# A change to a kernel

A Trainium2 kernel in raw Bass for eight cores. Each change is traced through the code before it is run; then its result is given, and at the end why.

## The inputs

From the reference program:

~~~python
D_MODEL = 2048
BATCH = 4
SEQ = 2048
DEPTH = 1
DEC_BATCH = 4
DEC_SEQ = 8192
N_MEM = 256
D_MIX = D_MODEL
EPS = 1e-6
SSD_WIDTH = D_MIX // 2
SSD_HEAD_DIM = 64
SSD_HEADS = SSD_WIDTH // SSD_HEAD_DIM
SSD_GROUPS = 2
SSD_STATE = 128
SSD_CHUNK = 128
D_CONV = 5
CONV_CH = SSD_WIDTH + 2 * SSD_GROUPS * SSD_STATE
DT_MIN = 1e-3
DT_MAX = 1e-1
ATT_WIDTH = D_MIX // 4
ATT_HEAD_DIM = 64
ATT_HEADS = ATT_WIDTH // ATT_HEAD_DIM
ATT_KV_HEADS = 2
WINDOW = 128
BLOCK = 128
MEM_WIDTH = D_MIX - SSD_WIDTH - ATT_WIDTH
MEM_HEADS = 4
MEM_HEAD_DIM = MEM_WIDTH // MEM_HEADS
IN_SIZES = (CONV_CH, SSD_WIDTH, 2 * SSD_HEADS,
            ATT_HEADS * ATT_HEAD_DIM, ATT_KV_HEADS * ATT_HEAD_DIM, ATT_KV_HEADS * ATT_HEAD_DIM, ATT_WIDTH,
            MEM_WIDTH, MEM_WIDTH)
D_IN = sum(IN_SIZES)
def setup_inputs(seed: int = 0) -> dict:
    key = jax.random.key(seed)
    ks = jax.random.split(key, 24)
    f32 = jnp.float32
    def nrm(k, shape, scale):
        return jax.random.normal(k, shape, f32) * scale
    u = jax.random.uniform(ks[8], (DEPTH, 2, SSD_HEADS), f32)
    dt0 = jnp.exp(u * (math.log(DT_MAX) - math.log(DT_MIN)) + math.log(DT_MIN))
    return {
        'x_prompt': nrm(ks[0], (BATCH, SEQ, D_MODEL), 1.0),
        'x_sample': nrm(ks[1], (DEC_BATCH, DEC_SEQ, D_MODEL), 1.0),
        'mem_prompt': nrm(ks[2], (BATCH, N_MEM, D_MODEL), 1.0),
        'mem_sample': nrm(ks[3], (DEC_BATCH, N_MEM, D_MODEL), 1.0),
        'norm_g': 1.0 + nrm(ks[4], (DEPTH, D_MODEL), 0.02),
        'w_in': nrm(ks[5], (DEPTH, D_MODEL, D_IN), D_MODEL ** -0.5),
        'conv_w': nrm(ks[6], (DEPTH, D_CONV, CONV_CH), D_CONV ** -0.5),
        'conv_b': nrm(ks[7], (DEPTH, CONV_CH), 0.02),
        'dt_bias': dt0 + jnp.log(-jnp.expm1(-dt0)),
        'a_log': jnp.log(jax.random.uniform(ks[9], (DEPTH, 2, SSD_HEADS), f32, minval=1.0, maxval=16.0)),
        'd_skip': 1.0 + nrm(ks[10], (DEPTH, SSD_HEADS), 0.02),
        'ssd_norm_g': 1.0 + nrm(ks[11], (DEPTH, SSD_WIDTH), 0.02),
        'q_norm_g': 1.0 + nrm(ks[12], (DEPTH, ATT_HEAD_DIM), 0.02),
        'k_norm_g': 1.0 + nrm(ks[13], (DEPTH, ATT_HEAD_DIM), 0.02),
        'sink': nrm(ks[14], (DEPTH, ATT_HEADS), 0.5),
        'mem_norm_g': 1.0 + nrm(ks[15], (DEPTH, D_MODEL), 0.02),
        'w_mem_kv': nrm(ks[16], (DEPTH, D_MODEL, 2 * MEM_WIDTH), D_MODEL ** -0.5),
        'mq_norm_g': 1.0 + nrm(ks[17], (DEPTH, MEM_HEAD_DIM), 0.02),
        'mk_norm_g': 1.0 + nrm(ks[18], (DEPTH, MEM_HEAD_DIM), 0.02),
        'w_out': nrm(ks[19], (DEPTH, D_MIX, D_MODEL), D_MIX ** -0.5),
    }
~~~

## The kernel

This version passes the check below. Parts that the changes do not touch are left out, as marked.

~~~python
import numpy as np
from contextlib import ExitStack
import concourse.bass as bass
import concourse.mybir as mybir
from concourse.bass_utils import run_bass_kernel_spmd
F32 = mybir.dt.float32
BF16 = mybir.dt.bfloat16
AF = mybir.ActivationFunctionType
ALU = mybir.AluOpType
AX = mybir.AxisListType
D = 2048
KC = 16
NMEM = 256
EPS = 1e-6
XF, XB, XW, XS, BT, BC, SB, REC = 0, 1024, 2048, 3072, 4096, 4352, 4864, 5888
HALF_TOK, HALF_OUT, HALF_MEM, HALVES = 0, 13, 21, 25
GROUP_HALVES = {"kv": (0,), "q": (1, 2), "mq": (3, 4)}
# ... lines 18 to 27 left out
class Sig:
# ... lines 29 to 38 left out
    def at(self, *event):
        if self.counting:
            return self.sem, self.value.get(event, 0)
        return self.sem, self.value[event]
# ... lines 43 to 63 left out
    def tensor_tensor(self, *a, **k):
        return self
    def scalar_tensor_tensor(self, *a, **k):
        return self
# ... lines 68 to 81 left out
    def wait_ge(self, *a, **k):
        return self
    def then_inc(self, *a, **k):
        return self
def build_program(segs):
# ... lines 87 to 94 left out
    xs = [din(f"x{i}", [T, D]) for i, (T, H) in enumerate(segs)]
    mems = [din(f"mem{i}", [NMEM, D]) for i in range(nseg)]
    w_feat = din("w_feat", [12, 128, KC, 128])
    w_big = din("w_big", [HALVES, 128, 4096])
    w_dt = din("w_dt", [128, KC, 32])
    g_norm = din("g_norm", [128, KC])
    g_ssd = din("g_ssd", [128, 8])
    g_mem = din("g_mem", [128, KC])
# ... lines 103 to 114 left out
    ys = [nc.dram_tensor(f"y{i}", [H, D], F32, kind="ExternalOutput").ap() for i, (T, H) in enumerate(segs)]
    wb = nc.dram_tensor("wb", [HALVES, 128, 4096], BF16, kind="Internal").ap()
    hn_st = nc.dram_tensor("hn_st", [n_own + nseg, 128, KC, 128], BF16, kind="Internal").ap()
    ck_st = nc.dram_tensor("ck_st", [n_own, 128, REC], BF16, kind="Internal").ap()
    dt_st = nc.dram_tensor("dt_st", [n_own, 128, 96], F32, kind="Internal").ap()
    with ExitStack() as es:
        def sb(name, shape, dt, stack=es):
            return stack.enter_context(nc.sbuf_tensor(name, list(shape), dt))
# ... lines 123 to 125 left out
        def sig(name, by=1):
            s = Sig(es.enter_context(nc.semaphore(name)), by)
            sigs.append(s)
            return s
        def bank(name):
            s = Bank(es.enter_context(nc.semaphore(name)))
            sigs.append(s)
# ... lines 133 to 145 left out
        with ExitStack() as sweep_a:
            cmat_f = sb("cmat_f", [128, 3, 128], F32, sweep_a)
            wf = sb("wf", [128, 12, KC, 128], BF16, sweep_a)
            hnT = sb("hnT", [128, 8, KC, 128], BF16, sweep_a)
            xin = sb("xin", [128, 2, D], F32, sweep_a)
# ... lines 151 to 158 left out
            hn = sb("hn", [128, D], BF16, sweep_a)
# ... lines 160 to 165 left out
            dend = sb("dend", [128, 4, 32], F32, sweep_a)
            onesf = sb("onesf", [128, 128], F32, sweep_a)
            wdt_f = bg_in[:, 0, 0:512].rearrange("p (k n) -> p k n", n=32)
            wdt = sb("wdt", [128, KC, 32], BF16, sweep_a)
            gn = sb("gn", [128, KC], F32, sweep_a)
            gs = sb("gs", [128, KC], F32, sweep_a)
            gm = sb("gm", [128, KC], F32, sweep_a)
            convw = sb("convw_s", [128, 12, 5], F32, sweep_a)
# ... lines 174 to 186 stand in the diff
        E = sb("E", [128, 16, 128], BF16)
        PT = sb("PT", [128, 2, 3, 512], BF16)
        PmT = sb("PmT", [128, 2, 512], BF16)
        CBm = sb("CBm", [128, 2, 2, 128], BF16)
        yo = sb("yo", [128, 512], F32)
        yg = sb("yg", [128, 1024], F32)
        oall = sb("oall", [128, D], BF16)
        S = sb("S", [128, 1024], F32)
# ... lines 195 to 199 left out
        sq = sb("sq", [128, 512], F32)
# ... lines 201 to 247 left out
        p_unit = sig("p_unit")
# ... lines 249 to 285 left out
        v_y = sig("v_y")
# ... lines 287 to 319 left out
        conv_no = {k: n for n, k in enumerate(sorted(conv_at, key=lambda k: (conv_at[k], feat_no[k])))}
        convs_of = {}
        for k_ in conv_no:
            convs_of.setdefault(conv_at[k_], []).append(k_)
# ... lines 324 to 326 left out
        for si_, ti_ in AT:
            last_ = max(conv_at[si_, ti_, cb_] for cb_ in feats_of(si_, ti_) if (si_, ti_, cb_) in conv_at)
            j_ = max(last_ + 1, free_from)
            for c_ in (3, 2, 1, 0):
                chunk_no[si_, 4 * ti_ + c_] = len(chunk_no)
                chunk_steps.setdefault(j_, []).append(("tr", si_, 4 * ti_ + c_))
                if 4 * ti_ + c_:
                    chunk_steps.setdefault(j_ + 2, []).append(("st", si_, 4 * ti_ + c_))
# ... lines 335 to 339 left out
        for (si_, ch_), n_ in chunk_no.items():
            if 0 < ch_ <= own[si_]:
                d_sb_before[n_], before_ = before_, n_
# ... lines 343 to 347 left out
        for q_ in range(n_quarters):
            prep_of.setdefault(prep_slots[q_ * len(prep_slots) // n_quarters], []).append(q_)
        def slot_a(j):
            if j < n_feat:
                si, ti, cb = feat_of[j]
                return AT.index((si, ti)), si, ti, cb
# ... lines 354 to 356 left out
        BTL = [(si, ti) for si in range(nseg) for ti in range(own_tiles[si])]
        CH = [(si, ch) for si in range(nseg) for ch in range(own[si])]
        ob_of = {k: n for n, k in enumerate(CH)}
        def keys_of(si, ch):
            NB = segs[si][0] // 128
            return [kb for kb in (ch - 1, ch, ch + 1) if 0 <= kb < NB]
        def kv_no(si, blk):
            return own_base[si] + si + blk
# ... lines 365 to 370 stand in the diff
            if t >= 0 and (t + 1 == len(BTL) or BTL[t + 1][0] != BTL[t][0]):
                kvs.append((BTL[t][0], own[BTL[t][0]]))
            kvs += nxt
            out += [[(("kv", 0),) + k for k in kvs[i:i + 2]] for i in range(0, len(kvs), 2)]
            out += [[(("q", 0),) + k] for k in nxt]
# ... lines 376 to 382 stand in the diff
        waiting = []
        def put_slot(units, steps):
            global_ntr = list(waiting)
            waiting.clear()
            for unit in units:
                plan_b.append(("unit", unit))
            for unit in global_ntr:
                plan_b.append(("ntr", unit))
            plan_b.extend(steps)
            for unit in units:
                if unit[0][0] in ("kv", "q", "mq", "mk"):
                    plan_b.append(("scale", unit))
                    waiting.append(unit)
        MEMB = [(si, mb) for si in range(nseg) for mb in range(2)]
# ... lines 397 to 417 stand in the diff
            put_slot(slot_, [])
        unit_no, group_no, group_key, group_last, group_first, half_no, load_no = {}, {}, [], {}, {}, {}, []
        norm_unit, ntr_no, res_no = {}, {}, {}
        for stage_ in plan_b:
            if stage_[0] == "unit":
                unit_ = stage_[1]
                unit_no[unit_] = len(unit_no)
                if not group_key or group_key[-1] != unit_[0]:
                    group_key.append(unit_[0])
                    group_first[len(group_key) - 1] = unit_
                group_no[unit_] = len(group_key) - 1
                group_last[len(group_key) - 1] = unit_
                if unit_[0][0] == "o":
                    res_no[unit_] = len(res_no)
                if unit_[0][0] in ("kv", "q", "mq", "mk"):
                    norm_unit[unit_] = len(norm_unit)
# ... lines 434 to 438 left out
        for g_, key_ in enumerate(group_key):
# ... lines 440 to 444 left out
        for ob_, (si_, ch_) in enumerate(CH):
            kbs_ = keys_of(si_, ch_)
            uses_ = [("cb",)] + [("s", 0, kb) for kb in kbs_[:2]] + [("s", 0, kb) for kb in kbs_[2:]] + [("s", 1, kb) for kb in kbs_]
            uses_ += [("seg", hq) for hq in range(4)] + [("pv", 0), ("pv", 1), ("ms", 0), ("ms", 1), ("mpv", 0), ("mpv", 1)]
            uses_ += [("y", 0), ("off", 0, 0), ("off", 0, 1), ("y", 1), ("off", 1, 0), ("off", 1, 1), ("st", 0), ("st", 1)]
            for use_ in uses_:
                acc_of[(ob_,) + use_] = turn % 4
# ... lines 452 to 485 left out
        def sp_setup(e):
# ... lines 487 to 498 left out
            for t_, d_, n_ in ((dtb_bc, dtb_d, "dtb"), (A_bc, alog_d, "alog"), (dskip_bc, dskip_d, "dskip"), (gq_bc, gq_d, "gq"),
                               (gk_bc, gk_d, "gk"), (esink, sink_d, "sink"), (gmq_bc, gmq_d, "gmq"), (gmk_bc, gmk_d, "gmk")):
                e.dma_start(out=t_[:], in_=d_.partition_broadcast(128)).then_inc(*d_const(n_))
# ... lines 502 to 518 left out
        def sp_chunk(e, kind, si, ch):
            n = chunk_no[si, ch]
            if kind == "tr" and ch < own[si]:
                ob, c, p = ob_of[si, ch], ch % 4, AT.index((si, ch // 4))
                e.wait_ge(*A[2 + conv_no[si, ch // 4, 11] % 2].at("cv", si, ch // 4, 11))
# ... lines 524 to 530 left out
            if kind == "st" and ch <= own[si]:
                e.wait_ge(*a_Sa.at(n))
                e.dma_start(out=ck_st[ob_of[si, ch - 1], :, SB:REC], in_=Sa_bf[:]).then_inc(*d_sb(n))
        def sp_sweep_a(e):
            sp_setup(e)
            for j in range(n_slots):
# ... lines 537 to 542 left out
                for step in chunk_steps.get(j - 1, []):
                    sp_chunk(e, *step)
                for q in prep_of.get(j, []):
# ... lines 546 to 548 left out
            for step in chunk_steps.get(n_slots - 1, []):
                sp_chunk(e, *step)
        def pe_norm(e, n):
            e.wait_ge(*a_hn.at(n))
            for h in range(2):
                e.wait_ge(*T[h].free_for("hn", n))
                for k in range(8 * h, 8 * h + 8):
                    ins = e.transpose(out=pv[:, k, :], in_=hn[:, k * 128:(k + 1) * 128], identity=identb)
                ins.then_inc(*p_hnT(n, h))
        def pe_feat(e, j):
# ... lines 559 to 566 left out
            s0 = p % 2 * 4
            n = 1 if halo_only(si, ti, cb) else 4
            for k in range(KC):
                ins = e.matmul(psA[j % 2][:, 0:n * 128].rearrange("p (s n) -> p s n", n=128), lhsT=wf[:, cb, k, :], rhs=hnT[:, s0:s0 + n, k, :],
                               start=k == 0, stop=k == KC - 1)
            ins.then_inc(*p_feat(j))
        def pe_conv(e, si, ti, cb):
# ... lines 574 to 579 left out
            for k in range(5):
                ins = e.matmul(psA[2 + n % 2][:], lhsT=Dw[:, cb, k, :], rhs=u[:, j % 15, k:k + 512], start=k == 0, stop=k == 4)
            ins.then_inc(*p_conv(si, ti, cb))
        def pe_dt(e, p):
# ... lines 584 to 587 left out
            for i in range(4):
                for k in range(KC):
                    ins = e.matmul(pd[:, i, :], lhsT=hnT[:, p % 2 * 4 + i, k, :], rhs=wdt[:, k, :], start=k == 0, stop=k == KC - 1)
            ins.then_inc(*p_dt(p))
        def pe_cum(e, p):
# ... lines 593 to 595 left out
            for i in range(4):
                for j, lh in enumerate((Tf_f, Tb_f, onesf[:])):
                    ins = e.matmul(pc[:, i, j, :], lhsT=lh, rhs=dq[:, p % 3, i, 0, :], start=True, stop=True)
            ins.then_inc(*p_cum(p))
        def pe_chunk_a(e, kind, si, ch):
            n, p, c = chunk_no[si, ch], AT.index((si, ch // 4)), ch % 4
            if kind == "tr":
                e.wait_ge(*A[2 + conv_no[si, ch // 4, 9] % 2].at("cv", si, ch // 4, 9))
                for h, cbs, use in ((0, range(8), "x"), (1, range(8, 10), "bt")):
                    e.wait_ge(*T[h].free_for(use, n))
                    for cb in cbs:
                        ins = e.transpose(out=psT[:, cb * 128:(cb + 1) * 128], in_=cv[:, p % 2, cb, c * 128:(c + 1) * 128], identity=identb)
                    ins.then_inc(*p_ctr(n, h))
# ... lines 609 to 615 left out
        def pe_sweep_a(e):
# ... lines 617 to 620 left out
            for j in range(n_slots):
# ... lines 622 to 624 left out
                for key in convs_of.get(j, []):
# ... lines 626 to 632 left out
                for step in chunk_steps.get(j, []):
# ... lines 634 to 662 left out
        def act_conv(e, si, ti, cb):
            n, p = conv_no[si, ti, cb], AT.index((si, ti))
# ... lines 665 to 695 left out
        def act_chunk_a(e, kind, si, ch):
            n = chunk_no[si, ch]
# ... lines 698 to 707 left out
            elif ch <= own[si]:
                e.wait_ge(*Y[1].at("S", n))
                if d_sb_before.get(n) is not None:
                    e.wait_ge(*d_sb.at(d_sb_before[n]))
                e.activation(out=Sa_bf[:], in_=Sa[:], func=AF.Copy).then_inc(*a_Sa(n))
        def act_sweep_a(e):
# ... lines 714 to 720 left out
            for j in range(n_slots):
# ... lines 722 to 727 left out
                for key in convs_of.get(j, []):
# ... lines 729 to 735 left out
                for step in chunk_steps.get(j, []):
# ... lines 737 to 741 left out
        def dve_wf(e, cb):
            e.wait_ge(*d_wf[cb % 2].at(cb))
            e.tensor_tensor(out=wf[:, cb], in0=wf_stage(cb), in1=bc(gn[:], [128, KC, 128], 2), op=ALU.mult).then_inc(*v_wf(cb))
        def dve_Dw(e, cb):
            for k in range(5):
                ins = e.tensor_scalar_mul(out=Dw[:, cb, k, :], in0=cmat_f[:, 0, :], scalar1=convw[:, cb, k:k + 1])
            if cb == 11:
                ins.then_inc(*v_Dw())
        def dve_dt(e, p):
# ... lines 751 to 753 left out
            e.tensor_tensor(out=dtmp[:], in0=psY[:, 512:640].rearrange("p (c n) -> p c n", n=32), in1=bc(dtb_bc[:], [128, 4, 32], 1),
                            op=ALU.add).then_inc(*Y[1]("dt", p))
# ... lines 756 to 766 left out
        def dve_dts(e, p):
            if p < len(AT):
                e.wait_ge(*a_dt.at("dtv", p))
                e.tensor_tensor(out=dq[:, p % 3, :, 0, :], in0=dq[:, p % 3, :, 3, :], in1=bc(A_bc[:], [128, 4, 32], 1), op=ALU.mult).then_inc(*v_dt("a4", p))
            if p:
                e.wait_ge(*a_dt.at("end", p - 1))
                e.tensor_tensor(out=dq[:, (p - 1) % 3, :, 4, :], in0=dq[:, (p - 1) % 3, :, 3, :], in1=dend[:], op=ALU.mult).then_inc(*v_dt("wgt", p - 1))
        def dve_bg(e, q):
# ... lines 775 to 779 left out
            e.tensor_tensor(out=bg_out[:].rearrange("p (k n) -> p k n", n=width), in0=bg_in[:, q % 2, :].rearrange("p (k n) -> p k n", n=width),
                            in1=bc(gcol, [128, k, width], 2), op=ALU.mult).then_inc(*v_bg(q))
        def dve_chunk_a(e, kind, si, ch):
            n, p, c = chunk_no[si, ch], AT.index((si, ch // 4)), ch % 4
            if kind == "tr":
# ... lines 785 to 790 left out
                def scaled(out, by):
                    return e.tensor_tensor(out=heads64(out), in0=heads64(xtok[:]), in1=bc(by, [128, 16, 64], 2), op=ALU.mult)
                if ch:
# ... lines 794 to 796 left out
                if ch < own[si]:
# ... lines 798 to 803 left out
            else:
                opening = ch == segs[si][0] // 128 - 1
# ... lines 806 to 810 left out
                if not opening:
                    e.wait_ge(*a_dt.at("end", p))
                    e.tensor_tensor(out=heads64(Sa[:]), in0=heads64(Sa[:]), in1=bc(dq[:, p % 3, c, 2, 16:32], [128, 16, 64], 2), op=ALU.mult).then_inc(*v_Sa("mul", n))
                    e.wait_ge(*v_Sa.at("mul", n))
                for g in range(2):
                    gs_ = slice(g * 512, (g + 1) * 512)
                    e.wait_ge(*p_sta.at(n, g))
                    if opening:
                        e.tensor_copy(out=Sa[:, gs_], in_=psY[:, gs_]).then_inc(*Y[g]("S", n))
                    else:
                        e.tensor_tensor(out=Sa[:, gs_], in0=Sa[:, gs_], in1=psY[:, gs_], op=ALU.add).then_inc(*Y[g]("S", n))
        def dve_sweep_a(e):
# ... lines 823 to 825 left out
            e.tensor_tensor(out=wdt[:], in0=wdt_f, in1=bc(gn[:], [128, KC, 32], 2), op=ALU.mult).then_inc(*v_par("wdt"))
# ... lines 827 to 832 left out
            e.tensor_tensor(out=gq_bc[:], in0=gq_bc[:], in1=gk_bc[:], op=ALU.mult)
            e.tensor_tensor(out=gmq_bc[:], in0=gmq_bc[:], in1=gmk_bc[:], op=ALU.mult).then_inc(*v_par("gains"))
            e.wait_ge(*v_par.at("gains"))
            for j in range(n_slots):
# ... lines 837 to 851 left out
                for step in chunk_steps.get(j, []):
                    dve_chunk_a(e, *step)
                for q in prep_of.get(j, []):
                    dve_bg(e, q)
        def pool_norm(e, n):
# ... lines 857 to 860 left out
            e.tensor_scalar(out=r, in0=ssx[:, n % 2:n % 2 + 1], scalar1=1.0 / D, scalar2=EPS, op0=ALU.mult, op1=ALU.add).then_inc(*g_rx("mean", n))
# ... lines 862 to 885 left out
                p, si, ti, cb = slot_a(j)
                if j < n_feat and p + 1 < len(AT) and cb in (0, 2, 4, 6):
                    pool_norm(e, 4 * p + 4 + cb // 2)
                if j < n_feat:
                    pool_u(e, j)
        def unit_psum(u):
            b = unit_no[u] % 2
            return Y[b], psY[:, b * 512:(b + 1) * 512]
# ... lines 894 to 900 stand in the diff
            return rec[:, m % 2, 0:4096].bitcast(F32)
        def ntr_psum(u):
            b = ntr_no[u] % 2
            return T[b], psT[:, b * 1024:b * 1024 + 512]
        def score_split(ob):
            si, ch = CH[ob]
            uses = [(g, kb) for g in range(2) for kb in keys_of(si, ch)]
            return (uses[:2], uses[2:5], uses[5:]) if len(uses) == 6 else (uses[:2], uses[2:], [])
        def opening(ob):
            return CH[ob][1] == 0
        def closing(ob):
            return CH[ob][1] == own[CH[ob][0]] - 1
        def acc(ob, *use):
            return A[acc_of[(ob,) + use]], psA[acc_of[(ob,) + use]]
        def last_reader(n):
            for si in range(nseg):
                if n <= kv_no(si, own[si]):
                    return ob_of[si, min(n - kv_no(si, 0) + 1, own[si] - 1)]
        def kv_unit(si, blk):
            return ("kv", 0), si, blk
        def head_shape(u):
            return {"kv": (2, 64), "q": (8, 64), "mq": (4, 128), "mk": (4, 128)}[u[0][0]]
        def sp_group(e, g):
            if g < len(group_key):
                for i, h in enumerate(half_no[g]):
                    if h >= 4:
                        e.wait_ge(*p_unit.at(group_last[half_group[h - 4]]))
                    e.dma_start(out=wring[:, h % 4, :], in_=wb[halves_of(group_key[g])[i]]).then_inc(*d_w[h % 4](h))
        def sp_hn_back(e, ob):
            si, blk = CH[ob]
            e.dma_start(out=hnB[:, ob % 4], in_=hn_st[kv_no(si, blk)]).then_inc(*d_hn[ob % 4](ob))
        def sp_hn_beyond(e, si):
            e.dma_start(out=hnL[:], in_=hn_st[kv_no(si, own[si])]).then_inc(*d_hn[4](si))
        def sp_rec(e, ob):
            if ob < len(CH):
# ... lines 936 to 947 left out
        def sp_sweep_b(e):
# ... lines 949 to 957 left out
            e.dma_start(out=zs[:].rearrange("p a n -> p (a n)")[:, 0:6144].bitcast(F32).rearrange("p (a n) -> p a n", n=512), in_=alibi_d).then_inc(*d_alibi())
            for m, (si, mb) in enumerate(MEMB):
# ... lines 960 to 964 left out
                e.wait_ge(*a_hn.at("m", len(MEMB) - 2 + ob))
                sp_rec(e, ob)
            for stage in plan_b:
                if stage[0] == "unit":
                    u = stage[1]
                    g = group_no[u]
                    if u == group_first[g] and g:
                        sp_group(e, g + 1)
# ... lines 973 to 979 stand in the diff
                        e.wait_ge(*p_unit.at(u))
                        sp_hn_beyond(e, u[1] + 1)
                if stage[0] == "s1" and stage[1]:
                    sp_rec(e, stage[1] + 1)
            for s in d_y:
                e.wait_ge(*s.all())
        def pe_unit(e, u):
            (kind, i), si, blk = u
# ... lines 988 to 991 left out
            if kind in ("mk", "mv"):
                src = oT[:, MEMB.index((si, blk))]
                for h in range(2):
                    e.wait_ge(*T[h].at("hn", "m", MEMB.index((si, blk))))
            elif kind == "o":
                src = oT_of(unit_ob(u))
                for h in range(2):
                    e.wait_ge(*T[h].at("o", unit_ob(u)))
# ... lines 1000 to 1002 left out
            else:
                src = hnB[:, unit_ob(u) % 4]
                e.wait_ge(*d_hn[unit_ob(u) % 4].at(unit_ob(u)))
            Yb, psum = unit_psum(u)
            e.wait_ge(*Yb.free_for("unit", u))
            halves = half_no[g]
            for k in range(KC):
                if kind == "kv":
                    ins = e.matmul(psum[:, 0:256], lhsT=src[:, k, :], rhs=wring[:, halves[0] % 4, k * 256:(k + 1) * 256], start=k == 0, stop=k == KC - 1)
                else:
                    ins = e.matmul(psum, lhsT=src[:, k, :], rhs=wring[:, halves[k // 8] % 4, k % 8 * 512:(k % 8 + 1) * 512], start=k == 0, stop=k == KC - 1)
            ins.then_inc(*p_unit(u))
        def pe_ntr(e, u):
            n = norm_unit[u]
            e.wait_ge(*(v_qn.at(n) if u[0][0] in ("kv", "mk") else unit_psum(u)[0].at("unit", u)))
            Tb, psum = ntr_psum(u)
            e.wait_ge(*Tb.free_for("ntr", u))
            for i in range(1 if u[0][0] == "kv" else 4):
                ins = e.transpose(out=psum[:, i * 128:(i + 1) * 128], in_=qn[:, n % 2, i * 128:(i + 1) * 128], identity=identb)
            ins.then_inc(*p_ntr(u))
        def pe_memory(e, m):
            e.wait_ge(*a_hn.at("m", m))
            for h in range(2):
                e.wait_ge(*T[h].free_for("hn", "m", m))
                for k in range(8 * h, 8 * h + 8):
                    ins = e.transpose(out=pv[:, k, :], in_=oall[:, k * 128:(k + 1) * 128], identity=identb)
                ins.then_inc(*p_hnT("m", m, h))
        def pe_scores(e, ob, uses):
            si, ch = CH[ob]
            for g, kb in uses:
                Ab, psum = acc(ob, "s", g, kb)
                e.wait_ge(*ntr_psum(kv_unit(si, kb))[0].at("ntr", kv_unit(si, kb)))
                e.wait_ge(*Ab.free_for("PT", ob, g, kb))
                ks = slice(g * 64, (g + 1) * 64)
                e.matmul(psum[:], lhsT=kT[ks, kv_no(si, kb) % 12, :], rhs=qT[ks, ob % 8, :], start=True, stop=False)
                e.matmul(psum[:], lhsT=identb, rhs=alibi_b[:, (kb - ch + 1) * 2 + g, :], start=False, stop=True).then_inc(*p_s(ob, g, kb))
# ... lines 1039 to 1045 left out
        def pe_pv(e, ob, g):
            si, ch = CH[ob]
            kbs = keys_of(si, ch)
# ... lines 1049 to 1051 left out
            po = psum[:, 0:260].rearrange("p (h n) -> p h n", n=65)
            for r in range(4):
                for n, kb in enumerate(kbs):
                    ins = e.matmul(po[:, r, :], lhsT=PT[:, g, kb - ch + 1, r * 128:(r + 1) * 128], rhs=vaug[:, kv_no(si, kb) % 12, g, :],
                                   start=n == 0, stop=n == len(kbs) - 1)
            ins.then_inc(*p_pv(ob, g))
        def pe_ms(e, ob, mc):
            si, ch = CH[ob]
            Ab, psum = acc(ob, "ms", mc)
            e.wait_ge(*ntr_psum((("mq", 0), si, ch))[0].at("ntr", (("mq", 0), si, ch)))
            e.wait_ge(*Ab.free_for("Pm", ob, mc))
            for h in range(4):
                ins = e.matmul(psum[:, h * 128:(h + 1) * 128], lhsT=mkT[:, si, h, mc * 128:(mc + 1) * 128], rhs=mqT[:, ob % 6, h * 128:(h + 1) * 128],
                               start=True, stop=True)
            ins.then_inc(*p_ms(ob, mc))
        def pe_mpv(e, ob, hp):
            si, ch = CH[ob]
# ... lines 1069 to 1071 left out
            po = psum[:, 0:258].rearrange("p (h n) -> p h n", n=129)
            for hh in range(2):
                for mc in range(2):
                    h = 2 * hp + hh
                    ins = e.matmul(po[:, hh, :], lhsT=PmT[:, mc, h * 128:(h + 1) * 128], rhs=mvaug[:, si, mc, h, :], start=mc == 0, stop=mc == 1)
            ins.then_inc(*p_mpv(ob, hp))
        def pe_y(e, ob, g):
# ... lines 1079 to 1083 left out
            for h in range(8 * g, 8 * g + 8):
                out = psum[:, (h - 8 * g) * 64:(h - 8 * g + 1) * 64]
                e.matmul(out, lhsT=E[:, h, :], rhs=r[:, XF + h * 64:XF + (h + 1) * 64], start=False, stop=False)
                ins = e.matmul(out, lhsT=X[:, 1, h, :], rhs=r[:, XB + h * 64:XB + (h + 1) * 64], start=False, stop=h == 8 * g + 7)
            ins.then_inc(*p_y(ob, g))
# ... lines 1089 to 1103 left out
        def pe_otr(e, ob):
            e.wait_ge(*a_o.at(ob))
            e.wait_ge(*acc(ob, "mpv", 1)[0].at("mo", ob, 1))
            for h in range(2):
                e.wait_ge(*T[h].free_for("o", ob))
                for k in range(8 * h, 8 * h + 8):
                    ins = e.transpose(out=pv[:, k, :], in_=oall[:, k * 128:(k + 1) * 128], identity=identb)
                ins.then_inc(*p_otr(ob, h))
        def pe_step(e, step, ob):
            r = rec[:, ob % 2]
            if step == "s0":
# ... lines 1115 to 1117 left out
                for g in range(2):
                    ins = e.matmul(psum[:, g * 128:(g + 1) * 128], lhsT=r[:, BC + g * 128:BC + (g + 1) * 128],
                                   rhs=r[:, BC + (2 + g) * 128:BC + (3 + g) * 128], start=True, stop=True)
                ins.then_inc(*p_cb(ob))
                q = ("q", 0), CH[ob][0], CH[ob][1]
# ... lines 1123 to 1130 left out
            elif step == "s3":
# ... lines 1132 to 1134 left out
            elif step == "s4":
# ... lines 1136 to 1138 left out
            elif step == "s5":
# ... lines 1140 to 1144 left out
            elif step == "s7":
                pe_off(e, ob, 0, 1)
                pe_y(e, ob, 1)
            elif step == "s8":
# ... lines 1149 to 1152 left out
            elif step == "otr":
                pe_otr(e, ob)
        def pe_sweep_b(e):
# ... lines 1156 to 1159 left out
            for stage in plan_b:
                if stage[0] == "unit":
# ... lines 1162 to 1164 left out
                elif stage[0] == "x0":
                    for si, mb in MEMB:
                        e.wait_ge(*ntr_psum((("mk", 0), si, mb))[0].at("ntr", (("mk", 0), si, mb)))
                        e.wait_ge(*unit_psum((("mv", 0), si, mb))[0].at("unit", (("mv", 0), si, mb)))
                elif stage[0] in STEPS:
                    pe_step(e, *stage)
        def act_memory(e, m):
# ... lines 1172 to 1176 left out
            e.activation(out=oall[:], in_=xm(m), func=AF.Square, accum_out=ssx[:, m % 2:m % 2 + 1]).then_inc(*a_sq("m", m))
            e.wait_ge(*g_rx.at("m", m))
            e.activation(out=oall[:], in_=xm(m), func=AF.Identity, scale=rstdx[:, m % 2:m % 2 + 1]).then_inc(*a_hn("m", m))
            e.wait_ge(*p_hnT.at("m", m, 1))
            e.activation(out=oT[:, m, 8:16, :], in_=pv[:, 8:16, :], func=AF.Copy).then_inc(*T[1]("hn", "m", m))
        def sq_free(e, u):
            n = sq_users.index(u)
            if n:
                before = sq_users[n - 1]
                e.wait_ge(*(v_ss.at(norm_unit[before]) if before in norm_unit else unit_psum(before)[0].at("unit", before)))
        def act_unit(e, u):
            (kind, i), si, blk = u
            Yb, psum = unit_psum(u)
            if kind == "o":
                return
            e.wait_ge(*p_unit.at(u))
            if kind == "mv":
                e.activation(out=mvaug[:, si, blk, :, 0:128], in_=psum.rearrange("p (h d) -> p h d", d=128), func=AF.Copy).then_inc(*Yb("unit", u))
            elif kind == "z":
                sq_free(e, u)
                e.activation(out=sq[:], in_=psum, func=AF.Tanh, scale=0.5).then_inc(*a_th(u))
            else:
                n = norm_unit[u]
                sq_free(e, u)
                if kind == "kv":
# ... lines 1202 to 1204 left out
                    e.activation(out=sq[:, 0:128], in_=psum[:, 0:128], func=AF.Square).then_inc(*a_usq(n))
                else:
                    e.activation(out=sq[:], in_=psum, func=AF.Square).then_inc(*a_usq(n))
        def act_scores(e, ob, uses):
            si, ch = CH[ob]
            for g, kb in uses:
                Ab, psum = acc(ob, "s", g, kb)
                e.wait_ge(*p_s.at(ob, g, kb))
                if ob:
                    e.wait_ge(*p_pv.at(ob - 1, g))
                e.activation(out=PT[:, g, kb - ch + 1, :], in_=psum[:], func=AF.Exp, scale=0.125).then_inc(*Ab("PT", ob, g, kb))
# ... lines 1216 to 1221 left out
        def act_y2(e, ob, g):
            e.wait_ge(*v_y.at("g", ob, g))
# ... lines 1224 to 1226 left out
            e.activation(out=oall[:, g * 512:(g + 1) * 512], in_=yg[:, g * 512:(g + 1) * 512], func=AF.Square, accum_out=ss2[:, g:g + 1]).then_inc(*a_y2(ob, g))
        def act_on(e, ob):
# ... lines 1229 to 1231 left out
            for g in range(2):
                gs_ = slice(g * 512, (g + 1) * 512)
                ins = e.activation(out=oall[:, gs_], in_=yg[:, gs_], func=AF.Identity, scale=rs2[:, g:g + 1])
            ins.then_inc(*a_o(ob))
        def act_step(e, step, ob):
            if step == "s0":
# ... lines 1238 to 1244 left out
            elif step == "s3":
                act_seg(e, ob, 2)
                act_seg(e, ob, 3)
            elif step == "s4":
# ... lines 1249 to 1254 left out
            elif step == "s8":
                act_y2(e, ob, 0)
            elif step == "s9":
                act_y2(e, ob, 1)
                if not closing(ob):
                    e.wait_ge(*acc(ob, "st", 1)[0].at("S", ob, 1))
                    e.wait_ge(*p_off.at(ob, 1, 0))
                    e.activation(out=Sbf[:], in_=S[:], func=AF.Copy).then_inc(*a_Sbf(ob))
            elif step == "otr":
# ... lines 1264 to 1272 stand in the diff
            for m in range(len(MEMB)):
                act_memory(e, m)
            for stage in plan_b:
                if stage[0] == "unit":
                    act_unit(e, stage[1])
                elif stage[0] == "on":
                    act_on(e, stage[1])
                elif stage[0] in STEPS:
                    if stage[0] == "s0" and stage[1]:
                        act_on(e, stage[1] - 1)
                    act_step(e, *stage)
        def dve_unit(e, u):
            (kind, i), si, blk = u
            Yb, psum = unit_psum(u)
# ... lines 1287 to 1295 stand in the diff
                e.wait_ge(*d_res[n % 4].at(n))
                e.tensor_tensor(out=res[:, n % 4, :], in0=psum, in1=res[:, n % 4, :], op=ALU.add).then_inc(*Yb("unit", u))
            elif kind != "mv":
                n = norm_unit[u]
                nh, hd = head_shape(u)
                e.wait_ge(*a_usq.at(n))
                if n >= 2:
                    e.wait_ge(*g_rs.at("mean", n - 2))
                e.tensor_reduce(out=ssn[:, n % 2, 0:nh], in_=sq[:, 0:nh * hd].rearrange("p (h d) -> p h d", d=hd), axis=AX.X, op=ALU.add).then_inc(*v_ss(n))
        def dve_scale(e, u):
# ... lines 1306 to 1308 left out
            Yb, psum = unit_psum(u)
# ... lines 1310 to 1315 left out
            if kind in ("q", "mq"):
                e.tensor_tensor(out=out, in0=p3, in1=by, op=ALU.mult).then_inc(*Yb("unit", u))
                return
            mid, gain = (kt, gq_bc) if kind == "kv" else (yo, gmq_bc)
# ... lines 1320 to 1322 left out
            e.tensor_tensor(out=m3, in0=p3, in1=by, op=ALU.mult).then_inc(*Yb("unit", u))
            e.wait_ge(*Yb.at("unit", u))
            e.tensor_tensor(out=out, in0=m3, in1=bc(gain[:], [128, nh, hd], 1), op=ALU.mult).then_inc(*v_qn(n))
        def dve_ntr(e, u):
# ... lines 1327 to 1331 left out
            elif kind == "kv":
# ... lines 1333 to 1336 left out
            else:
                ob = unit_ob(u)
# ... lines 1339 to 1342 left out
        def dve_X(e, ob, d, half):
            if ob >= len(CH):
# ... lines 1345 to 1349 left out
            e.tensor_tensor(out=X[:, d, h0:h0 + 8, :], in0=bc(recf(ob)[:, d * 16 + h0:d * 16 + h0 + 8], [128, 8, 128], 2),
                            in1=bc((Tf_b, Tb_b)[d], [128, 8, 128], 1), op=ALU.mult).then_inc(*v_X(ob, d, half))
        def dve_M(e, ob, hq):
# ... lines 1353 to 1355 left out
            e.tensor_tensor(out=X[:, 1, hs, :], in0=E[:, hs, :], in1=bc(CBm[:, 1, hq // 2, :], [128, 4, 128], 1), op=ALU.mult).then_inc(*v_M("b", ob, hq))
            e.wait_ge(*v_M.at("b", ob, hq))
            e.tensor_tensor(out=E[:, hs, :], in0=E[:, hs, :], in1=bc(CBm[:, 0, hq // 2, :], [128, 4, 128], 1), op=ALU.mult).then_inc(*v_M(ob, hq))
        def dve_pv(e, ob, g):
            Ab, psum = acc(ob, "pv", g)
            po = psum[:, 0:260].rearrange("p (h n) -> p h n", n=65)
            dn = den[:, g]
            e.wait_ge(*p_pv.at(ob, g))
            e.tensor_tensor(out=dn, in0=po[:, :, 64], in1=esink[:, 4 * g:4 * g + 4], op=ALU.add).then_inc(*v_den("sum", ob, g))
            e.wait_ge(*v_den.at("sum", ob, g))
            e.reciprocal(out=dn, in_=dn).then_inc(*v_den("rec", ob, g))
            e.wait_ge(*v_den.at("rec", ob, g))
            if ob:
# ... lines 1369 to 1375 stand in the diff
            Ab, psum = acc(ob, "mpv", hp)
            po = psum[:, 0:258].rearrange("p (h n) -> p h n", n=129)
            dn = den[:, 2 + hp]
            e.wait_ge(*p_mpv.at(ob, hp))
            e.reciprocal(out=dn[:, 0:2], in_=po[:, :, 128]).then_inc(*v_den("m", ob, hp))
# ... lines 1381 to 1387 stand in the diff
            Ab, psum = acc(ob, "off", g, d)
            e.wait_ge(*p_off.at(ob, g, d))
            if d == 0 and (g or ob):
                e.wait_ge(*(v_y.at("g", ob, 0) if g else v_y.at("g", ob - 1, 1)))
            by = recf(ob)[:, 32 + 16 * d + 8 * g:32 + 16 * d + 8 * g + 8]
            out = psum if d else yo
            done = v_y("off", ob, g) if d else Ab("off", ob, g, d)
            e.tensor_tensor(out=heads64(out[:]), in0=heads64(psum[:]), in1=bc(by, [128, 8, 64], 2), op=ALU.mult).then_inc(*done)
        def dve_y(e, ob, g):
            Ab, psum = acc(ob, "y", g)
            e.wait_ge(*p_y.at(ob, g))
            e.wait_ge(*acc(ob, "off", g, 0)[0].at("off", ob, g, 0))
            e.tensor_tensor(out=yo[:], in0=yo[:], in1=psum[:], op=ALU.add).then_inc(*Ab("y", ob, g))
        def dve_gate(e, ob, g):
            gs_ = slice(g * 512, (g + 1) * 512)
            e.wait_ge(*acc(ob, "y", g)[0].at("y", ob, g))
            Ab, psum = acc(ob, "off", g, 1)
            e.wait_ge(*v_y.at("off", ob, g))
            e.tensor_tensor(out=yo[:], in0=yo[:], in1=psum[:], op=ALU.add).then_inc(*Ab("off", ob, g, 1))
# ... lines 1407 to 1413 stand in the diff
                cbp = psum[:, 0:256].rearrange("p (g n) -> p g n", n=128)
                if opening(ob):
                    if ob:
                        e.wait_ge(*p_off.at(ob - 1, 1, 0))
                    e.memset(Sbf[:], 0.0).then_inc(*v_S("zero", ob))
                e.wait_ge(*p_cb.at(ob))
                if ob:
                    e.wait_ge(*v_M.at(ob - 1, 3))
                e.tensor_tensor(out=CBm[:, 0, :, :], in0=cbp, in1=bc(Tf_b, [128, 2, 128], 1), op=ALU.mult)
                e.tensor_tensor(out=CBm[:, 1, :, :], in0=cbp, in1=bc(Tb_b, [128, 2, 128], 1), op=ALU.mult).then_inc(*Ab("CB", ob))
# ... lines 1424 to 1426 left out
            elif step == "s3":
# ... lines 1428 to 1430 left out
            elif step == "s4":
                dve_pv(e, ob, 1)
                dve_X(e, ob + 1, 0, 0)
            elif step == "s5":
# ... lines 1435 to 1437 left out
            elif step == "s6":
                dve_off(e, ob, 0, 0)
                dve_y(e, ob, 0)
                if not opening(ob):
                    e.wait_ge(*a_Sbf.at(ob - 1))
                    e.tensor_tensor(out=heads64(S[:]), in0=heads64(S[:]), in1=bc(recf(ob)[:, 64:80], [128, 16, 64], 2), op=ALU.mult).then_inc(*v_S("mul", ob))
            elif step == "s7":
# ... lines 1445 to 1447 left out
            elif step == "s8":
# ... lines 1449 to 1452 left out
            elif step == "s9":
# ... lines 1454 to 1457 left out
                for g in range(2):
                    Ab, psum = acc(ob, "st", g)
                    gs_ = slice(g * 512, (g + 1) * 512)
                    e.wait_ge(*p_st.at(ob, g))
                    if opening(ob):
                        e.tensor_copy(out=S[:, gs_], in_=psum[:]).then_inc(*Ab("S", ob, g))
                    else:
                        e.tensor_tensor(out=S[:, gs_], in0=S[:, gs_], in1=psum[:], op=ALU.add).then_inc(*Ab("S", ob, g))
                dve_X(e, ob + 1, 1, 1)
        def dve_sweep_b(e):
            wait_sweep_a(e)
            e.wait_ge(*d_alibi.at())
            e.tensor_copy(out=alibi_b[:], in_=zs[:].rearrange("p a n -> p (a n)")[:, 0:6144].bitcast(F32).rearrange("p (a n) -> p a n", n=512)).then_inc(*v_par("alibi"))
            for m in range(len(MEMB)):
                e.wait_ge(*p_hnT.at("m", m, 0))
                e.tensor_copy(out=oT[:, m, 0:8, :], in_=pv[:, 0:8, :]).then_inc(*T[0]("hn", "m", m))
            e.wait_ge(*v_par.at("alibi"))
            for stage in plan_b:
                if stage[0] == "unit":
# ... lines 1477 to 1481 left out
                elif stage[0] == "x0":
# ... lines 1483 to 1485 left out
                elif stage[0] in STEPS:
                    dve_step(e, *stage)
        def pool_memory(e, m):
# ... lines 1489 to 1492 left out
            e.tensor_scalar(out=r, in0=ssx[:, m % 2:m % 2 + 1], scalar1=1.0 / D, scalar2=EPS, op0=ALU.mult, op1=ALU.add).then_inc(*g_rx("m mean", m))
            e.wait_ge(*g_rx.at("m mean", m))
            e.tensor_tensor(out=r, in0=r, in1=mhalf[:, 0:1], op=ALU.pow).then_inc(*g_rx("m", m))
        def pool_unit(e, u):
            (kind, i), si, blk = u
            if kind == "o":
                n = res_no[u]
                e.wait_ge(*unit_psum(u)[0].at("unit", u))
                e.dma_start(out=ys[si][blk * 128:(blk + 1) * 128, i * 512:(i + 1) * 512], in_=res[:, n % 4, :]).then_inc(*d_y[n % 4](n))
            elif u in norm_unit:
# ... lines 1503 to 1506 left out
                if n >= 2:
                    before = norm_unit_of[n - 2]
                    e.wait_ge(*unit_psum(before)[0].at("unit", before))
                e.tensor_scalar(out=r, in0=ssn[:, n % 2, 0:nh], scalar1=1.0 / hd, scalar2=EPS, op0=ALU.mult, op1=ALU.add).then_inc(*g_rs("mean", n))
                e.wait_ge(*g_rs.at("mean", n))
                e.tensor_tensor(out=r, in0=r, in1=mhalf[:, 0:nh], op=ALU.pow).then_inc(*g_rs(n))
        def pool_sweep_b(e):
# ... lines 1514 to 1518 left out
            for stage in plan_b:
                if stage[0] == "unit":
                    pool_unit(e, stage[1])
                elif stage[0] == "s9":
# ... lines 1523 to 1526 left out
                    e.tensor_scalar(out=rs2[:], in0=ss2[:], scalar1=1.0 / 512, scalar2=4 * EPS, op0=ALU.mult, op1=ALU.add).then_inc(*g_y("mean", ob))
# ... lines 1528 to 1556 left out
def _consts():
# ... lines 1558 to 1565 left out
    s_ = i[:, None]
    t_ = i[None, :]
    for o in range(3):
        dist = np.abs(t_ - s_ - 128 * (o - 1)).astype(np.float32)
# ... lines 1570 to 1576 left out
def _rows(W):
    return W.reshape(KC, 128, W.shape[1]).transpose(1, 0, 2)
# ... lines 1579 to 1581 left out
def _core_params(p, rev):
    w_in = p["w_in"]
    xbc, zssd, dtc, q, k, v, zatt, mq, zmem = np.split(w_in, np.cumsum([1536, 1024, 32, 512, 128, 128, 512, 512])[:], axis=1)
# ... lines 1585 to 1593 left out
    q = q.reshape(D, 2, 4, 64).transpose(0, 2, 1, 3).reshape(D, 512)
    kv = np.ascontiguousarray(_rows(np.concatenate([k, v], axis=1))).reshape(128, 4096)
    big = [kv] + _halves(np.concatenate([q, mq, zssd, zatt, zmem], axis=1)) + _halves(p["w_out"]) + _halves(p["w_mem_kv"])
    cmat, al = _consts()
    f = np.float32
    out = {
        "w_feat": np.ascontiguousarray(_rows(xbc).reshape(128, KC, 12, 128).transpose(2, 0, 1, 3)),
        "w_big": np.stack(big),
        "w_dt": np.ascontiguousarray(np.concatenate([dt_f, dt_b], 1).reshape(KC, 128, 32).transpose(1, 0, 2)),
        "g_norm": np.ascontiguousarray(p["norm_g"].reshape(KC, 128).T),
        "g_ssd": np.ascontiguousarray(p["ssd_norm_g"].reshape(8, 128).T),
        "g_mem": np.ascontiguousarray(p["mem_norm_g"].reshape(KC, 128).T),
# ... lines 1606 to 1621 left out
def run_layer(seq_groups, params, n_pairs):
# ... lines 1623 to 1627 left out
    for c in range(2 * n_pairs):
        kk, par = c // 2, c % 2
        m = dict(cp[par])
        for i, (x, mem) in enumerate(seq_groups):
# ... lines 1632 to 1634 left out
        in_maps.append(m)
    res = run_bass_kernel_spmd(nc, in_maps, core_ids=list(range(2 * n_pairs)))
    outs = []
    for i, (x, mem) in enumerate(seq_groups):
        T = x.shape[1]
        H = T // 2
        y = np.empty((n_pairs, T, D), np.float32)
# ... lines 1642 to 1648 left out
        outs.append(y)
# ... lines 1650 to 1654 left out
~~~

## The check

Each version is built for the chip and then run in the instruction-level simulator with its race detector on. The run must end, and the outputs must be finite and agree with the reference within bounds. A version can fail by a data race, a semaphore race, a deadlock, NaN or inf, wrong values, a read of memory that it has not written, or a refusal by the build. The simulator fills memory that was never written with NaN and refuses most reads of bytes that still belong to an earlier tile.

## Change 1, to the kernel above

~~~diff
--- before.py
+++ after.py
@@ -174,13 +174,13 @@
             convb = sb("convb_s", [128, 12], F32, sweep_a)
         wring = sb("wring", [128, 4, 4096], BF16)
         hnB = sb("hnB", [128, 4, KC, 128], BF16)
-        zs = sb("zs", [128, 6, D], BF16)
+        zs = sb("zs", [128, 5, D], BF16)
         hnL = sb("hnL", [128, KC, 128], BF16)
         qT = sb("qT", [128, 8, 512], BF16)
         mqT = sb("mqT", [128, 6, 512], BF16)
         kT = sb("kT", [128, 12, 128], BF16)
         vaug = sb("vaug", [128, 12, 2, 65], BF16)
-        oT = sb("oT", [128, 5, KC, 128], BF16)
+        oT = sb("oT", [128, 6, KC, 128], BF16)
         rec = sb("rec", [128, 2, REC], BF16)
         dts = sb("dts", [128, 2, 96], F32)
         X = sb("X", [128, 2, 16, 128], BF16)
@@ -365,6 +365,7 @@
         def blocks_b(t):
             si, ti = BTL[t]
             return [(si, 4 * ti + i) for i in range(4)]
+        Z_ORDER = (2, 3, 0, 1)
         def dense_of(t):
             kvs, out = [], []
             nxt = blocks_b(t + 1) if t + 1 < len(BTL) else []
@@ -376,7 +377,7 @@
             if t >= 1:
                 out += [[(("o", i),) + k] for i in range(4) for k in blocks_b(t - 1)]
             out += [[(("mq", 0),) + k] for k in nxt]
-            out += [[(("z", i),) + k] for i in range(4) for k in nxt]
+            out += [[(("z", i),) + k] for i in Z_ORDER for k in nxt]
             return out
         STEPS = ("s0", "s1", "otr", "s2", "s3", "s4", "s5", "s6", "s7", "s8", "s9")
         plan_b = []
@@ -397,21 +398,20 @@
         for kind_ in ("mk", "mv"):
             for si_, mb_ in MEMB:
                 put_slot([((kind_, 0), si_, mb_)], [])
-        for slot_ in dense_of(-1):
-            put_slot(slot_, [])
-        put_slot([], [])
-        plan_b.append(("x0",))
-        for t_ in range(len(BTL)):
-            slots_ = dense_of(t_)
-            keys_ = blocks_b(t_)
-            for c_ in range(4):
-                ob_ = ob_of[keys_[c_]]
-                mine_ = slots_[len(slots_) * c_ // 4:len(slots_) * (c_ + 1) // 4]
-                steps_ = [(s_, ob_ - 1 if s_ == "otr" else ob_) for s_ in STEPS if s_ != "otr" or ob_]
-                if not mine_:
-                    put_slot([], steps_)
-                for i_, units_ in enumerate(mine_):
-                    put_slot(units_, steps_[len(steps_) * i_ // len(mine_):len(steps_) * (i_ + 1) // len(mine_)])
+        dense_ = [slot_ for t_ in range(-1, len(BTL)) for slot_ in dense_of(t_)]
+        opens_ = dense_.index([(("z", Z_ORDER[1]),) + CH[0]]) - 3
+        needs_ = dense_.index([(("z", Z_ORDER[0]),) + CH[-4]]) - 2
+        pace_ = (needs_ - opens_, len(CH) - 4)
+        steps_at = {}
+        for ob_ in range(len(CH)):
+            steps_ = [(s_, ob_ - 1 if s_ == "otr" else ob_) for s_ in STEPS if s_ != "otr" or ob_]
+            for i_, step_ in enumerate(steps_):
+                at_ = opens_ + (ob_ * len(steps_) + i_) * pace_[0] // (pace_[1] * len(steps_))
+                steps_at.setdefault(min(at_, len(dense_) - 1), []).append(step_)
+        for n_, slot_ in enumerate(dense_):
+            if n_ == opens_:
+                plan_b.append(("x0",))
+            put_slot(slot_, steps_at.get(n_, []))
         put_slot([], [])
         plan_b += [("on", len(CH) - 1), ("otr", len(CH) - 1)]
         for slot_ in [[(("o", i),) + k] for i in range(4) for k in blocks_b(len(BTL) - 1)]:
@@ -894,7 +894,7 @@
         def unit_ob(u):
             return ob_of[u[1], u[2]]
         def oT_of(ob):
-            return hnB[:, ob % 4] if ob >= len(CH) - 4 else oT[:, ob % 5]
+            return hnB[:, ob % 4] if ob >= len(CH) - 4 else oT[:, ob % 6]
         def recf(ob):
             return dts[:, ob % 2, :]
         def xm(m):
@@ -973,7 +973,7 @@
                     for n, key in res_of.items():
                         if unit_no[key] == unit_no[u] + 2:
                             sp_res(e, n)
-                    if u[0] == ("z", 3) and unit_ob(u) + 4 < len(CH):
+                    if u[0] == ("z", Z_ORDER[-1]) and unit_ob(u) + 4 < len(CH):
                         e.wait_ge(*p_unit.at(u))
                         sp_hn_back(e, unit_ob(u) + 4)
                     if u[0][0] == "kv" and u[2] == own[u[1]] and u[1] + 1 < nseg:
@@ -1264,9 +1264,9 @@
                 for h in range(2):
                     e.wait_ge(*p_otr.at(ob, h))
                     if ob >= len(CH) - 4:
-                        e.wait_ge(*p_unit.at((("z", 3),) + CH[ob]))
-                    elif ob >= 5:
-                        e.wait_ge(*p_unit.at((("o", 3),) + CH[ob - 5]))
+                        e.wait_ge(*p_unit.at((("z", Z_ORDER[-1]),) + CH[ob]))
+                    elif ob >= 6:
+                        e.wait_ge(*p_unit.at((("o", 3),) + CH[ob - 6]))
                     e.activation(out=oT_of(ob)[:, 8 * h:8 * h + 8, :], in_=pv[:, 8 * h:8 * h + 8, :], func=AF.Copy).then_inc(*T[h]("o", ob))
         def act_sweep_b(e):
             wait_sweep_a(e)
@@ -1287,9 +1287,9 @@
             if kind == "z":
                 ob = unit_ob(u)
                 e.wait_ge(*a_th.at(u))
-                if ob >= 6:
-                    e.wait_ge(*v_y.at("g", ob - 6, 1))
-                e.scalar_tensor_tensor(out=zs[:, ob % 6, i * 512:(i + 1) * 512], in0=sq[:], scalar=1.0, in1=psum, op0=ALU.add, op1=ALU.mult).then_inc(*Yb("unit", u))
+                if ob >= 5:
+                    e.wait_ge(*v_y.at("g", ob - 5, 1))
+                e.scalar_tensor_tensor(out=zs[:, ob % 5, i * 512:(i + 1) * 512], in0=sq[:], scalar=1.0, in1=psum, op0=ALU.add, op1=ALU.mult).then_inc(*Yb("unit", u))
             elif kind == "o":
                 n = res_no[u]
                 e.wait_ge(*p_unit.at(u))
@@ -1369,7 +1369,7 @@
                 e.wait_ge(*p_otr.at(ob - 1, 1))
             for r in range(4):
                 c0 = 1024 + (4 * g + r) * 64
-                ins = e.scalar_tensor_tensor(out=oall[:, c0:c0 + 64], in0=po[:, r, 0:64], scalar=dn[:, r:r + 1], in1=zs[:, ob % 6, c0:c0 + 64],
+                ins = e.scalar_tensor_tensor(out=oall[:, c0:c0 + 64], in0=po[:, r, 0:64], scalar=dn[:, r:r + 1], in1=zs[:, ob % 5, c0:c0 + 64],
                                              op0=ALU.mult, op1=ALU.mult)
             ins.then_inc(*Ab("o", ob, g))
         def dve_mpv(e, ob, hp):
@@ -1381,7 +1381,7 @@
             e.wait_ge(*v_den.at("m", ob, hp))
             for hh in range(2):
                 c0 = 1536 + (2 * hp + hh) * 128
-                ins = e.scalar_tensor_tensor(out=oall[:, c0:c0 + 128], in0=po[:, hh, 0:128], scalar=dn[:, hh:hh + 1], in1=zs[:, ob % 6, c0:c0 + 128],
+                ins = e.scalar_tensor_tensor(out=oall[:, c0:c0 + 128], in0=po[:, hh, 0:128], scalar=dn[:, hh:hh + 1], in1=zs[:, ob % 5, c0:c0 + 128],
                                              op0=ALU.mult, op1=ALU.mult)
             ins.then_inc(*Ab("mo", ob, hp))
         def dve_off(e, ob, g, d):
@@ -1407,7 +1407,7 @@
             e.wait_ge(*Ab.at("off", ob, g, 1))
             if ob:
                 e.wait_ge(*a_o.at(ob - 1))
-            e.tensor_tensor(out=yg[:, gs_], in0=yo[:], in1=zs[:, ob % 6, gs_], op=ALU.mult).then_inc(*v_y("g", ob, g))
+            e.tensor_tensor(out=yg[:, gs_], in0=yo[:], in1=zs[:, ob % 5, gs_], op=ALU.mult).then_inc(*v_y("g", ob, g))
         def dve_step(e, step, ob):
             if step == "s0":
                 Ab, psum = acc(ob, "cb")
~~~

### Trace

1. The diff, in order.
- `zs` goes from 6 to 5 slots and `oT` from 5 to 6.
- `Z_ORDER = (2, 3, 0, 1)` reorders the z units in `dense_of`.
- The planner replaces the per-tile spread of steps with one global list `dense_`, plus `opens_`, `needs_`, `pace_` and `steps_at`.
- `oT_of` uses modulo 6.
- `sp_hn_back` is triggered by `Z_ORDER[-1]`.
- The `otr` copy waits on z `Z_ORDER[-1]`, or on o 3 of `ob - 6`.
- The z write waits on `v_y.at("g", ob - 5, 1)` and writes `zs[:, ob % 5]`.
- Three readers (`dve_pv`, `dve_mpv`, `dve_gate`) use `ob % 5`.

2. Space. One `zs` slot is 2048 x 2 = 4096 bytes per partition, and one `oT` slot is 16 x 128 x 2 = 4096 bytes, so the sum is unchanged. The alibi staging takes `[:, 0:6144]` of `zs`, which now has 10240 elements, so it fits. Memory blocks use `oT[:, m]` for m = 0 to 3 with two sequences, below 6.

3. `oT` reuse. The ACT copy for `ob` from 6 up waits for unit o 3 of `ob - 6`, the last reader of slot `ob % 6`. The last four blocks go to `hnB[:, ob % 4]` after z 1 of that block, which is now the last z unit to read it. The indices and waits match.

4. The dense list, with own blocks 32 and 8 (half of 8192 and 2048 in blocks of 128): `CH` has 40 entries and `BTL` has 10 tiles.
- `dense_of(-1)`: kv 0-1, q 2-5, mq 6-9, z2 10-13, z3 14-17, z0 18-21, z1 22-25. That is 26 slots.
- `dense_of(0)`: no o units because of `if t >= 1`, so 26 slots: kv 26-27, q 28-31, mq 32-35, z2 of blocks 4-7 at 36-39, z3 40-43, z0 44-47, z1 48-51.
- `dense_of(1)`: two kv slots, 4 q, 16 o, 4 mq, 16 z, so 42 slots.
- `dense_of(2)` to `dense_of(8)`: 42 slots each, except `dense_of(7)`, which has three kv slots and so 43.
- `dense_of(9)`: 1 + 16 = 17 slots. The total is 406.

5. The pace. `opens_` is the index of z3 of block 0 less 3, so 14 - 3 = 11. `dense_of(8)` begins at 26 + 26 + 43 + 6 x 42 = 347, and its first z2 is at 347 + 2 + 4 + 16 + 4 = 373, so `needs_` = 371. `pace_` = (360, 36), ten slots per block. For block 0 (10 steps), step i lands at 11 + i. For later blocks (11 steps), step i lands at 11 + 10 ob + floor(10 i / 11). Within a slot `put_slot` emits the units first and the steps after them.
- Block 0: s0 at 11, s8 at 19, s9 at 20.
- Block 1: s0 and s1 at 21, otr at 22, s8 at 29, s9 at 30.
- Block 2: s0 and s1 at 31, s7 at 38, s8 at 39, s9 at 40.
- Block 39: s0 at 401, and the tail is clamped to 405.

6. Where does the second gate of a block run on VectorE? `dve_gate(e, ob, 1)` waits for y 1 and off (1, 1). PE issues `pe_off(e, ob, 0, 1)` and `pe_y(e, ob, 1)` in s7; the accumulator order puts off (1, 0) and off (1, 1) after y 1, so gate 1 cannot be met before s8. ACT's s9 issues `act_y2(e, ob, 1)`, which waits on `v_y.at("g", ob, 1)`, so the increment belongs to s8 or s9. The DVE bodies of s8 and s9 are left out, but the bounds hold without them.

7. Are the z columns written before they are read, for block 0? z2 at slot 10 precedes the pv scaling of s4 at 15. z3 at 14 precedes the memory output, whose PE part comes after pv. z0 at 18 precedes gate 0, because the unit stands before steps in slot 18. z1 of block 0 is at slot 22, while gate 1 is at 20 at the latest. `dve_gate` has no wait on the z unit; only its place on VectorE put the unit ahead of the read, and that is now reversed. Gate 1 would thus read `zs[:, 0, 512:1024]` while it still holds the alibi staging, which fills slots 0 to 2. Those bytes are written, so this is stale data rather than unwritten memory. For block 1, z1 at 23 comes before s8 at 29, so only block 0 is hit.

8. Does the new reuse wait of `zs` always look backwards on VectorE? The write has `if ob >= 5: e.wait_ge(*v_y.at("g", ob - 5, 1))`, and it is executed by VectorE in plan order. The increment comes from VectorE too, in `dve_gate`.
- Block 5: z2 at 37 waits for gate (0, 1) at 19 or 20, behind it.
- Block 6: z2 at 38 waits for gate (1, 1) at 29 or 30, behind it.
- Block 7: z2 at 39 waits for gate (2, 1). Block 2 has s8 at 39 and s9 at 40. The unit of slot 39 stands before the steps of slot 39, so even s8 is too late.

9. Can anything let that wait pass? `v_y` is incremented by `done = v_y("off", ob, g)` and by the gates, all on VectorE. The target for ("g", 2, 1) is the count including that gate, and nothing earlier on the queue supplies it. The Trainium skill (PSUM page) states that the VectorE queue is strict FIFO, so the blocked write of `zs[:, 2, 1024:1536]` holds the gate behind it. VectorE thus waits on its own later instruction. With the former six slots the target for block 7 would have been gate (1, 1), already behind.

10. The rest, briefly. Later tiles spend 42 slots per four blocks against 40 of steps, so the pinch is early. The kv block beyond sequence 0 is at slot 304, before block 31 starts at 321. Clamping the tail to slot 405 keeps the steps in order. These places add no earlier stop.

11. Weighing. Block 0's second gate would take stale alibi values and spoil an output, but no output is compared unless the run ends. The wait of z2 for block 7 cannot be met on any schedule, and PE, ACT and Pool then stop behind it. The forecast is a hang, with wrong values as the next fault in line.

Verdict before the run: it deadlocks (chance of passing: 3 in 100).

### Result

The version produced NaN or inf.

~~~text
NonfiniteError: dt.float32@yg_set+512:[[1024, 128], [1, 512]]_acted has 6718 nonfinite elements, 10.2508544921875%
~~~

## Trying a fix

Step 7 holds: `yg_set+512` is gate 1's half of `yg`, and 6718 of the 65536 elements of its `_acted` are nonfinite from stale alibi bytes. Near the end, block 36's gate precedes z1 at slot 385. A repair must tie both pace ends to z1 and clear step 8's wait.

~~~diff
--- before.py
+++ after.py
@@ -399,7 +399,7 @@
             for si_, mb_ in MEMB:
                 put_slot([((kind_, 0), si_, mb_)], [])
-        dense_ = [slot_ for t_ in range(-1, len(BTL)) for slot_ in dense_of(t_)]
-        opens_ = dense_.index([(("z", Z_ORDER[1]),) + CH[0]]) - 3
-        needs_ = dense_.index([(("z", Z_ORDER[0]),) + CH[-4]]) - 2
+        dense_ = dense_of(-1) + [[]] * 6 + [slot_ for t_ in range(len(BTL)) for slot_ in dense_of(t_)]
+        opens_ = dense_.index([(("z", Z_ORDER[-1]),) + CH[0]]) - 8
+        needs_ = dense_.index([(("z", Z_ORDER[-1]),) + CH[-4]]) - 8
         pace_ = (needs_ - opens_, len(CH) - 4)
         steps_at = {}
~~~

The pace runs from slot 14 to 383. Block 0 has s8 at 22, with its z1; block 36 has both at 391. Six empty slots move block 7's z2 to 45, after block 2's s9 at 43. Block 6's s9 at 84 precedes z2 of block 11 at 87. The `oT` waits stay behind, and no space is added. Risk remains in left-out waits and in block 39, clamped to slot 411; a pass is likelier than not. Chance of passing: 77 in 100.

The patched version passed the check.

The pass confirms the z1 order and the clearance for block 7; neither edit ran alone, and the patched version was not run on a chip. It cures both faults by plan order, giving up six slots' dense work beside the steps and opening three slots later. "Step 7 holds" goes too far: that step's "only block 0 is hit" is false. The try's "must tie both pace ends to z1" is also stricter than needed: against these two faults, any plan that puts each z unit ahead of its readers and each reuse wait behind its gate would serve. A wait in `dve_gate` on the z unit could not replace that order: both run on VectorE, so where the unit stands later, such a wait would turn the bad read into a hang.

## Why change 1 failed

The read needs z1 of its block earlier on the VectorE queue, where both run in program order, and `dve_gate` waits on no z unit. Before the change each tile's z units came ahead of all its steps, through `dense_of(t - 1)` or ahead of `x0`. The staged fp32 alibi, read as bf16, likely gives the non-finite values; its constants are not fully printed.

A chip would be harmed too: the code's VectorE program order itself puts the read first, and the Trainium skill (PSUM page) calls that queue strict FIFO.

The trace in hindsight. Step 7 found the fault, but step 11 ranked it below the hang. It assumed that "no output is compared unless the run ends". The check lists "NaN or inf" apart from "wrong values", and the run shows it raised in the activation of `act_y2` over the intermediate `yg`, about slot 20, long before the blocked unit at slot 39. Step 7 also spoke only of stale data: fp32 words read as bf16 by `dve_gate` can lead to non-finite values further on. Its "only block 0 is hit" is false as well: the dense list takes 42 slots per tile against 40 of steps, so z1 of blocks 32 and 36 (slots 343 and 385) also comes after their s9 (340 and 380), and z1 of block 28 (slot 300) after its s8 (299).

Steps 8 and 9 recount correctly: z2 of block 7 stands at 39, ahead of block 2's s8 at 39. So the hang likely lay behind the reported failure; no run reached it. In the patched version that unit stands at 45 and block 2's s9 at 43, so the wait looks backwards.

To carry over. When a schedule is re-spread so that program order alone puts a producer ahead of its reader, compare their slots for every block, since the gap can shrink at either end or between; if several faults appear, rank them by when the run meets them, since this check stops at non-finite values on the way.
